# A change to a kernel

A Trainium2 kernel in raw Bass. Each change is traced through the code before it is run; then its result is given, and at the end why.

## The inputs

From the reference program:

~~~python
D_MODEL = 1024
BATCH = 1
SEQ = 256
DEPTH = 2
N_MIXERS = 2
GRID_W = 64
S5_WIDTH = D_MODEL // 2
S5_GROUP = 16
S5_STATE = 64
S5_GROUPS = S5_WIDTH // S5_GROUP
DT_MIN = 1e-3
DT_MAX = 1e-1
N_HEADS = 16
HEAD_DIM = D_MODEL // N_HEADS
WIN_ROWS_MAX = 8
WIN_COLS = 16
Q_COL_BLOCK = 16
COL_BAND = Q_COL_BLOCK + WIN_COLS
N_COL_BLOCKS = GRID_W // Q_COL_BLOCK
N_GROUPS = 4
EXPERTS_PER_GROUP = 8
TOP_K_IN_GROUP = 2
EXPERT_FF = D_MODEL // 4
PLE_DIM = 256
N_S5_LAYERS = (DEPTH + 1) // 2
N_NAT_LAYERS = DEPTH // 2
RMS_EPS = 1e-6
MASK_VALUE = -1e30
kernel_name = "hybrid_s5_natten_hmoe_encoder"
~~~

The reference program's inputs, by name, type and shape:

~~~text
x: float32 [1, 256, 1024]
p: float32 [2, 1, 256, 256]
norm_mix: float32 [2, 1024]
norm_ffn: float32 [2, 1024]
norm_ple: float32 [2, 1024]
s5_w_in: float32 [1, 1024, 512]
s5_lam_re: float32 [1, 2, 32, 64]
s5_lam_im: float32 [1, 2, 32, 64]
s5_log_dt: float32 [1, 2, 32]
s5_b_re: float32 [1, 2, 32, 64, 16]
s5_b_im: float32 [1, 2, 32, 64, 16]
s5_c_re: float32 [1, 2, 32, 16, 64]
s5_c_im: float32 [1, 2, 32, 16, 64]
s5_d: float32 [1, 512]
s5_w_out: float32 [1, 512, 2048]
nat_w_qkv: float32 [1, 1024, 3072]
nat_q_norm: float32 [1, 64]
nat_k_norm: float32 [1, 64]
nat_rpb: float32 [1, 16, 15, 31]
nat_w_o: float32 [1, 1024, 1024]
moe_w_group: float32 [2, 1024, 4]
moe_b_group: float32 [2, 4]
moe_w_expert: float32 [2, 1024, 32]
moe_b_expert: float32 [2, 32]
moe_w_gate: float32 [2, 4, 8, 1024, 256]
moe_w_up: float32 [2, 4, 8, 1024, 256]
moe_w_down: float32 [2, 4, 8, 256, 1024]
ple_w_proj: float32 [2, 256, 1024]
ple_w_gate: float32 [2, 1024, 1024]
~~~

## The kernel

This version passes the check below. Parts that the changes do not touch are left out, as marked.

~~~python
import math
from contextlib import ExitStack
import concourse.bass as bass
from concourse import mybir
F32 = mybir.dt.float32
F32R = mybir.dt.float32r
U32 = mybir.dt.uint32
I32 = mybir.dt.int32
ALU = mybir.AluOpType
ACT = mybir.ActivationFunctionType
AX = mybir.AxisListType
P = 128
D = 1024
T = 256
TT = T // P
KD = D // P
EPS = 1e-6
SG, SH, SP_ = 32, 16, 64
SW = SG * SH
L = 8
NC_ = T // L
NH, HD, GW, ROWS = 16, 64, 64, 4
WR, WC = 8, 16
MASKV = -1e30
NG, EG = 4, 8
NE = NG * EG
FF = 256
CAP = 64
GE = 4
GS = GE * CAP
NSTEP = NE // GE
MAGIC = 12582912.0
TWO_PI_HI = 6.28125
TWO_PI_LO = 2 * math.pi - 6.28125
TURN = 6.2831850
def bc(ap, axis, n):
    dims = [list(d) for d in ap.ap]
    dims.insert(axis, [0, n])
    return bass.AP(ap.tensor, ap.offset, dims)
def program(nc, I, out):
    ctx = ExitStack()
    with ctx:
        sems = {}
        def S(name):
            if name not in sems:
                sems[name] = ctx.enter_context(nc.semaphore(name))
            return sems[name]
        base = 16512
        addr = [base]
        def at(name, shape, dtype, off):
            return nc.alloc_sbuf_tensor_at(name, shape, dtype, offset=off)
        def new(name, shape, dtype=F32):
            n = 4
            for s in shape[1:]:
                n *= s
            n = (n + 31) // 32 * 32
            t = at(name, shape, dtype, addr[0])
            addr[0] += n
            return t
# ... lines 60 to 78 left out
        A_H = A0 + 8192
        hhi = at("hhi", [P, TT, D], F32R, A_H)
        hlo = at("hlo", [P, TT, D], F32R, A_H + 8192)
        A_XG = A_H + 16384
        xg = at("xg", [P, 2, GE, KD, 2, CAP], F32R, A_XG)
        hT = at("hT", [P, KD, T], F32, A_XG)
        A_HI = A_XG + 32768
        whi = at("whi", [P, 4, 2, 2 * FF], F32R, A_HI)
        wlo = at("wlo", [P, 4, 2, 2 * FF], F32R, A_HI + 16384)
        A_O = A_HI + 32768
# ... lines 89 to 91 left out
        A_S = A_O + 8192
# ... lines 93 to 96 left out
        A_W = A_S + 2048 + 4096
# ... lines 98 to 101 left out
        A_R = A_W + 5632
        RS = 6144
        assert A_R + 4 * RS * 4 <= 229368
        ring = [at(f"ring{s}", [P, RS], F32, A_R + s * RS * 4) for s in range(4)]
        PS = ctx.enter_context(nc.psum_tensor("PS", [P, 8, 512], F32))
        rpbr = nc.dram_tensor("rpbr", (NH * (2 * WR - 1), 2 * WC - 1), F32, kind="Internal").ap()
        ud = nc.dram_tensor("ud", (SW, T), F32, kind="Internal").ap()
        yd = nc.dram_tensor("yd", (SW, T), F32, kind="Internal").ap()
        def kp(w, k):
            return w.rearrange("(p k) n -> p k n", k=k)
        items = []
        def item(s, *parts):
            items.append((s, parts))
            return len(items) - 1
        IT = {}
# ... lines 117 to 121 left out
        def moe_items(i, s0):
            off_moe.append(s0)
            moe_item.append(len(items))
            for e in range(NE):
                g, j = divmod(e, EG)
                item((e + s0) % 4,
                     (0, I["moe_w_gate"][i, g, j].rearrange("(p k) n -> p (k n)", k=KD)),
                     (2048, I["moe_w_up"][i, g, j].rearrange("(p k) n -> p (k n)", k=KD)),
                     (4096, I["moe_w_down"][i, g, j].rearrange("(p k) n -> p (k n)", k=2)))
        def ple_items(i, s0):
            wg = kp(I["ple_w_gate"][i], KD)
            a = item(s0 % 4, (0, wg[:, :, 0:512]))
            b = item((s0 + 1) % 4, (0, I["ple_w_proj"][i].rearrange("(p k) n -> p (k n)", k=2)),
                     (2048, I["p"][i, 0, 0:P, :]), (2048 + 256, I["p"][i, 0, P:T, :]))
            c = item((s0 + 2) % 4, (0, wg[:, :, 512:1024]))
            return (a, b, c)
# ... lines 138 to 159 left out
        def arrived(eng, n):
            eng.wait_ge(loaded[items[n][0]], 48 * nth[n])
        def expert_loaded(i, g, jj):
            return (g + (nth[moe_item[i] + jj % GE] + jj // GE)) * 48
        UNITS = [([0], [1], [2]),
# ... lines 165 to 167 left out
        ALL_UNITS = ["weights", "selT"] + list(range(KD))
        M_FIRST = len(ALL_UNITS)
# ... lines 170 to 176 left out
        M_STEP = m_
        M_BASE = M_FIRST + M_STEP * (NSTEP - 1) + GE
        NSTEP_SEL = NSTEP + 1
        W_AT = M_POS[2][3]
        SELT_AT = M_POS[3][1]
        def use(i, g, off):
            return M_BASE * i + M_FIRST + M_STEP * g + off
        def WSLOT_M(i, g, jj):
            if isinstance(g, int) and g * GE + jj < GE:
                return M_BASE * i + 1
            return use(i, g + (jj // GE - 1), W_AT) + 1
# ... lines 188 to 190 left out
        def gain_of(n):
            if n % 3 == 2:
                return gain_hi, S("gain_hi_loaded"), 16 * (n // 3 + 1)
            return gain_s, S("gain_s_loaded"), 16 * (n // 3 * 2 + n % 3 + 1)
        O1 = A_R + RS * 4
        s5W = at("s5W", [P, 2, SG, L, SH], F32, A_XG)
        s5V = at("s5V", [P, 2, SG, L, SH], F32, A_HI)
        s5WT = at("s5WT", [P, 2, SG, P], F32, A_R + 2 * RS * 4)
        s5T = at("s5T", [P, SG, P], F32, A_R + 2 * RS * 4 + 32768)
        ct = [at(f"ct{n}", [P, SG, NC_], F32, A_O + 4096 * n) for n in range(2)]
        s5hT = at("s5hT", [P, KD, T], F32, A_H)
        uT = at("uT", [P, SW // P, L, NC_], F32, A_H)
        us = at("us", [P, SG, NC_], F32, A_H + 4096)
        ct0, ct1 = ct
        tmpD = at("tmpD", [P, SG // 2, L, SH], F32, A_R + 2 * RS * 4 + 32768)
        tmpP = at("tmpP", [P, SG // 2, L, SH], F32, A_R + 2 * RS * 4 + 40960)
        tmsk = at("tmsk", [P, 2, 4, P], F32, A_S)
        braw = at("braw", [P, 2, SG, SH], F32, A_H + 8192)
        bbar = at("bbar", [P, 2, SG, SH], F32, A_H + 8192 + 4096)
        stab = at("stab", [P, SG, NC_], F32, A_H + 8192)
        ctab = at("ctab", [P, SG, NC_], F32, A_W)
        rp = at("rp", [NH * (2 * WR - 1) // 2, 2, 2 * WC - 1], F32, A_W + 4096)
        rpf = at("rpf", [NH * (2 * WR - 1) // 2, 2, 2 * WC - 1], F32, A_W + 4352)
        dec = at("dec", [P, SG, NC_], F32, O1 + 18432)
        craw = at("craw", [P, 2, 4, 2, SP_], F32, A_R + 16384)
        cT = at("cT", [P, 2, SG, SH], F32, A_R + 16384 + 4096)
        mask = at("mask", [P, 2, P], F32, A_S + 4096)
        lam = at("lam", [SG, 2, 2, SP_], F32, O1)
        ldt = at("ldt", [SG, 2], F32, O1 + 1024)
        dtt = at("dtt", [SG, 2], F32, O1 + 1056)
        pq = at("pq", [SG, 14, 2 * SP_], F32, O1 + 1088)
        prmT = at("prmT", [P, 4, SG], F32, O1 + 8256)
        wp_i = at("wp_i", [P, L], I32, O1 + 8768)
        wp = at("wp", [P, L], F32, O1 + 8800)
        cidx_i = at("cidx_i", [P, NC_], I32, O1 + 8832)
        cidx = at("cidx", [P, NC_], F32, O1 + 8960)
        t32 = at("t32", [P, 4, SG], F32, O1 + 9088)
        pw = at("pw", [P, 8, SG, L], F32, O1 + 9600)
        sc = [at(f"sc{n}", [P, SG, NC_], F32, A_XG + 4096 * n) for n in range(8)]
        yT = [at(f"yT{n}", [P, SW // P, T], F32, A_XG + 4096 * n) for n in range(5)]
        glu = [at(f"glu{n}", [P, 512], F32, A_XG + 20480 + 2048 * n) for n in range(2)]
        RX = A_XG + 16384
        wr = at("wr", [P, KD, NG + NE], F32, A_W + 4096)
        rbias = at("rbias", [P, NG + NE], F32, A_W + 5248)
        gl = at("gl", [P, TT, 8], F32, RX + 1312)
        el = at("el", [P, TT, NE], F32, RX + 1376)
        gmx = at("gmx", [P, TT, 8], F32, RX + 1632)
        gix = at("gix", [P, TT, 8], U32, RX + 1696)
# ... lines 239 to 291 left out
        NOV = 3 * NE
        def overflow(eng, i, body, first=None, last=None):
            eng.wait_ge(S("many_ready"), i + 1)
            with eng.If(eng.value_load(many[0:1, 0:1], min_val=0, max_val=2 * T) > 0):
                if first:
                    first()
                with eng.Fori(0, NOV) as n:
                    body(n)
                if last:
                    last()
        SB = (0, 1, 6)
        def seq(eng, sem):
            n = [0]
            def link(ins):
                n[0] += 1
                ins.then_inc(sem, 1)
                eng.wait_ge(sem, n[0])
            return link
        NB = 4
        @block.sync
        def _(sp):
            def load(n):
                s, parts = items[n]
                if prev[n] is not None:
                    name, value = done[prev[n]]
                    sp.wait_ge(S(name), value)
                for j, (c, src) in enumerate(parts):
                    w = 1
                    for m in src.shape[1:]:
                        w *= m
                    dst = ring[s][:, c:c + w]
                    if len(src.shape) == 3:
                        dst = dst.rearrange("p (k n) -> p k n", k=src.shape[1])
                    sp.dma_start(dst, src).then_inc(loaded[s], 48 - 16 * (len(parts) - 1) if j == 0 else 16)
            sp.dma_start(x[:, :, :], I["x"][0].rearrange("(a p) d -> p a d", p=P)).then_inc(S("x_loaded"), 16)
            load(IT["w_in"])
            sp.wait_ge(S("uT_half"), 2)
            sp.dma_start(ud.rearrange("(k p) t -> p k t", p=P),
                         uT[:, :, :, :].rearrange("p k s c -> p k (s c)")).then_inc(S("ud_written"), 16)
            sp.wait_ge(S("ud_written"), 16)
            uv = ud.rearrange("(g h) (s c) -> s h g c", h=SH, s=L)
            for s in range(L):
                sp.dma_start(us[SH * s:SH * s + SH, :, :], uv[s]).then_inc(S("us_loaded"), 16)
            load(IT["w_out"][0])
            sp.wait_ge(S("dec_ready"), 1)
            sp.wait_ge(S("s5V_re"), 2)
            load(IT["w_out"][1])
            yv = yd.rearrange("(g h) (s c) -> s h g c", h=SH, s=L)
            sp.wait_ge(S("ys_half"), 2)
            for s in range(L):
                sp.dma_start(yv[s], sc[6][SH * s:SH * s + SH, :, :]).then_inc(S("yd_written"), 16)
            sp.wait_ge(S("yd_written"), 16 * L)
            sp.dma_start(yT[0][:, :, :], yd.rearrange("(k p) t -> p k t", p=P)).then_inc(S("yT_loaded"), 16)
            for i in range(2):
                m0 = moe_item[i]
                for e in range(GE):
                    load(m0 + e)
                wviews = [I["moe_w_gate"][i].rearrange("g j (p k) n -> p (g j) (k n)", k=KD),
                          I["moe_w_up"][i].rearrange("g j (p k) n -> p (g j) (k n)", k=KD),
                          I["moe_w_down"][i].rearrange("g j (p k) n -> p (g j) (k n)", k=2)]
                with sp.Fori(1, NSTEP) as g:
                    for j in range(GE):
                        s = items[m0 + j][0]
                        sp.wait_ge(S("d_done"), g * GE + (NE * i + j - GE + 1))
                        for c, w in enumerate(wviews):
                            sp.dma_start(ring[s][:, 2048 * c:2048 * c + 2048],
                                         w[:, bass.ds(g * GE + j, 1), :].rearrange("p e n -> p (e n)"))\
                                .then_inc(loaded[s], 16)
                def more(n):
                    sp.wait_ge(S(f"ov_free{i}"), n + 1)
                    e = n % NE
                    for c, w in enumerate(wviews):
                        sp.dma_start(ring[s_ov][:, 2048 * c:2048 * c + 2048],
                                     w[:, bass.ds(e, 1), :].rearrange("p e n -> p (e n)"))\
                            .then_inc(S(f"ov_loaded{i}"), 16)
                s_ov = items[m0][0]
                sp.wait_ge(S("d_done"), NE * (i + 1))
                overflow(sp, i, more, lambda: sp.sem_inc(S(f"ov_free{i}"), 1),
                         lambda: sp.wait_ge(S(f"ov_free{i}"), NOV + 1))
                for n in IT["ple"][i]:
                    load(n)
                if i == 0:
                    for n in IT["qkv"] + IT["wo"]:
                        load(n)
            sp.wait_ge(S("x_out"), 1)
            sp.dma_start(out[0].rearrange("(a p) d -> p a d", p=P), x[:, :, :]).then_inc(S("stored"), 16)
            sp.wait_ge(S("stored"), 16)
        @block.gpsimd
        def _(pool):
# ... lines 381 to 412 left out
            def norm_pow(n):
                pool.wait_ge(S("ms_ready"), n + 1)
                pool.tensor_tensor(rstd[:, 0:TT], ms[:, 0:TT], mhalf[:, 0:TT], ALU.pow).then_inc(S("rstd_ready"), 1)
# ... lines 416 to 420 left out
            norm_pow(0)
            pool.wait_ge(S("cT_ready"), 2)
            pool.wait_ge(S("pw_ready"), 1)
            for q in range(2):
# ... lines 425 to 427 left out
                pool.tensor_tensor(s5V[:, 0, g0], s5V[:, 0, g0], tmpP[:, :, :, :], ALU.add)\
                    .then_inc(S("s5V_re"), 1)
                pool.wait_ge(S("s5V_re"), q + 1)
            pool.wait_ge(S("rpbr_written"), 16)
            norm_pow(1)
            norm_pow(2)
            norm_pow(3)
            for part in range(2):
# ... lines 436 to 449 left out
                for hh in range(hp):
                    b = bias[part][:, hh].rearrange("p a r c -> p (a r) c")
                    pool.tensor_tensor(b, b, bc(negh[:, ::-1], 1, TT * ROWS), ALU.add).then_inc(S("bias_ready"), 1)
                if part == 0:
                    for t in range(TT):
# ... lines 455 to 460 left out
        def _(ac):
            link = seq(ac, S("act_own"))
            def load_gain(n):
                dst, sem, _ = gain_of(n)
                ac.dma_start(dst[:, :], bc(gains[n], 0, P)).then_inc(sem, 16)
            def load_router(i):
                ac.dma_start(wr[:, :, 0:NG], kp(I["moe_w_group"][i], KD)).then_inc(S("router_loaded"), 16)
                ac.dma_start(wr[:, :, NG:], kp(I["moe_w_expert"][i], KD)).then_inc(S("router_loaded"), 16)
                ac.dma_start(rbias[:, 0:NG], bc(I["moe_b_group"][i], 0, P)).then_inc(S("router_loaded"), 16)
                ac.dma_start(rbias[:, NG:], bc(I["moe_b_expert"][i], 0, P)).then_inc(S("router_loaded"), 16)
            ac.dma_start(lam[:, 0], I["s5_lam_re"][0].rearrange("d g p -> g d p")).then_inc(S("lam_loaded"), 16)
            ac.dma_start(lam[:, 1], I["s5_lam_im"][0].rearrange("d g p -> g d p")).then_inc(S("lam_loaded"), 16)
            ac.dma_start(ldt[:, :], I["s5_log_dt"][0].rearrange("d g -> g d"), allow_slow_non_contiguous=True).then_inc(S("lam_loaded"), 16)
            for c, nm in enumerate(("s5_c_re", "s5_c_im")):
                for d in range(2):
# ... lines 476 to 481 left out
            load_gain(0)
            ac.dma_start(dskip[:, :], I["s5_d"][0].rearrange("(k p) -> p k", p=P), allow_slow_non_contiguous=True).then_inc(S("d_loaded"), 16)
            def norm_sq(n):
                if n == 0:
                    ac.wait_ge(S("x_loaded"), 16)
                else:
                    ac.wait_ge(S("x_ready"), n)
                for t in range(TT):
                    ac.activation(h[:, t, :], x[:, t, :], ACT.Square, accum_out=ss[:, t:t + 1])\
                        .then_inc(S("ss_ready"), 1)
            def norm_evict(n, dst):
                for kq in range(2):
                    ac.wait_ge(S("h_T"), 2 * n + kq + 1)
                    ac.activation(dst[:, 4 * kq:4 * kq + 4, 0:P], PS[:, NB + kq, :].rearrange("p (k t) -> p k t", k=4),
                                  ACT.Copy).then_inc(S("hT_a"), 1)
# ... lines 497 to 502 left out
            for c in range(2):
                ac.wait_ge(S("c_T"), c + 1)
                ac.activation(cT[:, c], PS[:, 1 + c, :].rearrange("p (g h) -> p g h", h=SH), ACT.Copy)\
                    .then_inc(S("cT_ready"), 1)
            ac.wait_ge(S("phase_ready"), 1)
            ac.activation(pw[:, 3], pw[:, 0], ACT.Exp)
            ac.activation(pw[:, 4], pw[:, 0], ACT.Exp, scale=-1.0)
            ac.activation(t32[:, 1], prmT[:, 0], ACT.Exp, scale=float(L))
            ac.activation(pw[:, 5], pw[:, 1], ACT.Sin, scale=TURN)
            ac.activation(pw[:, 6], pw[:, 2], ACT.Sin, scale=TURN).then_inc(S("powx_ready"), 1)
            norm_sq(0)
            norm_evict(0, s5hT)
# ... lines 515 to 517 left out
            for b in range(2):
                ac.activation(uT[:, 2 * b:2 * b + 2].rearrange("p k s c -> p k s c"),
                              PS[:, 4 + b, :].rearrange("p (k c s) -> p k s c", k=2, s=L), ACT.Copy)\
                    .then_inc(S("uT_half"), 1)
            for n in range(SG // 2):
                ac.wait_ge(S("W_T"), n + 1)
                ac.activation(s5WT[:, :, 2 * n:2 * n + 2, :].rearrange("p r g n -> p g r n"),
                              PS[:, 2 + n % 2, :].rearrange("p (g r n) -> p g r n", g=2, r=2), ACT.Copy)\
                    .then_inc(S("WT_ready"), 1)
            ac.wait_ge(S("cphase_ready"), 1)
            ac.activation(stab[:, :, :], ct0[:, :, :], ACT.Sin, scale=TURN)
            ac.activation(ctab[:, :, :], ct1[:, :, :], ACT.Sin, scale=TURN).then_inc(S("ctab_ready"), 1)
            ac.wait_ge(S("y_done"), 1)
            for b in range(2):
                ac.activation(sc[6][:, 16 * b:16 * b + 16, :], PS[:, 2 + b, :].rearrange("p (g c) -> p g c", c=NC_),
                              ACT.Copy).then_inc(S("ys_half"), 1)
            load_gain(1)
            ac.wait_ge(S("inner_ready"), 1)
            ac.activation(yT[3][:, :, :], yT[2][:, :, :], ACT.Tanh, scale=math.sqrt(2 / math.pi))\
                .then_inc(S("tanh_ready"), 1)
            for n in range(4):
                ac.wait_ge(S("glu_done"), n + 1)
                if n >= 2:
                    ac.wait_ge(S("glu_used"), n - 1)
                ac.activation(glu[n % 2][:, :], PS[:, 5 + 2 * (n % 2), :], ACT.Sigmoid).then_inc(S("sig_ready"), 1)
            def evict(m, dst, src):
                ac.wait_ge(S("m_written"), m + 1)
                ac.activation(dst, src, ACT.Copy).then_inc(S("m_evicted"), 1)
            def chunk(i, g, jj, c):
                n = 4 * NE * i + 4 * GE * g + 4 * jj + c
                s = items[moe_item[i] + jj % GE][0]
                if c == 0:
                    ac.wait_ge(loaded[s], expert_loaded(i, g, jj))
                if not (isinstance(n, int) and n < 4):
                    ac.wait_ge(S("split_used"), n - 3)
                r = ring[s][:, 0:4096].rearrange("p (u n) -> p u n", u=2)[:, :, 512 * c:512 * c + 512]
                ac.activation(whi[:, c].rearrange("p k (u f) -> p u k f", u=2),
                              r.rearrange("p u (k f) -> p u k f", k=2), ACT.Copy).then_inc(S("hi_ready"), 1)
            def fold(i, e):
                ac.wait_ge(S("split_used"), (NE * i + e) * 4 + 4)
                ac.activation(flo[:, :], PS[64:P, 0, :], ACT.Copy).then_inc(S("flo_ready"), 1)
            def silu(i, e):
                ac.wait_ge(S("gu_ready"), NE * i + e + 1)
                ac.activation(act[:, :], gu[:, 0:FF], ACT.Silu).then_inc(S("silu_ready"), 1)
            def units(par, lst, m):
                for n, u in enumerate(lst):
                    if u == "selT":
                        evict(m + n, selT[:, par].rearrange("p a t -> p (a t)"), PS[:, 1, :])
                    elif u == "weights":
                        evict(m + n, wslot[0:64, par, :], PS[0:64, 1, 0:GE])
                    else:
                        evict(m + n, xg[:, par, :, u].rearrange("p e c j -> p c e j"),
                              PS[:, 1, :].rearrange("p (c e j) -> p c e j", c=2, e=GE))
# ... lines 571 to 576 left out
                def part(n):
                    if not last:
                        units(1 - par, UNITS[j][n], use(i, g, M_POS[j][n + 1]))
# ... lines 580 to 632 left out
            def moe_more(i):
                def more(n):
                    name = lambda what: S(f"ov_{what}{i}")
                    ac.wait_ge(name("gu"), n + 1)
                    ac.activation(slu[:, :], PS[0:CAP, 2, 0:FF], ACT.Silu).then_inc(name("silu"), 1)
                overflow(ac, i, more)
# ... lines 639 to 700 left out
        def _(ve):
# ... lines 702 to 705 left out
            def norm_scale(n):
                ve.wait_ge(S("ss_ready"), TT * (n + 1))
                ts(ms[:, 0:TT], ss[:, 0:TT], 1.0 / D, EPS, ALU.mult, ALU.add).then_inc(S("ms_ready"), 1)
                gain, sem, value = gain_of(n)
                ve.wait_ge(sem, value)
                ve.wait_ge(S("rstd_ready"), n + 1)
                for t in range(TT):
                    stt(h[:, t, :], x[:, t, :], rstd[:, t:t + 1], gain[:, :], ALU.mult, ALU.mult)\
                        .then_inc(S("h_ready"), 1)
            def norm_evict(n, dst):
                for kq in range(2):
                    ve.wait_ge(S("h_T2"), 2 * n + kq + 1)
                    ve.tensor_copy(dst[:, 4 * kq:4 * kq + 4, P:T],
                                   PS[:, NB + 2 + kq, :].rearrange("p (k t) -> p k t", k=4)).then_inc(S("hT_d"), 1)
# ... lines 720 to 730 left out
            link(stt(v[4], v[3], -1.0, v[3], ALU.mult, ALU.min))
            ts(v[4], v[4], math.pi / 2, None, ALU.add).then_inc(S("ang_ready"), 1)
            re, im = lam[:, 0], lam[:, 1]
            link(tt(v[10], re, re, ALU.mult))
# ... lines 735 to 748 left out
            link(tt(v[12], v[12], v[10], ALU.mult))
            ts(v[2], v[3], 1 / (2 * math.pi), None, ALU.mult).then_inc(S("coef_ready"), 1)
            ve.wait_ge(S("prm_T"), 1)
            link(ve.tensor_copy(prmT[:, :, :].rearrange("p a g -> p (a g)"), PS[:, 0, 0:4 * SG]))
            ve.wait_ge(S("consts"), 1)
            link(tt(pw[:, 0], bc(prmT[:, 0, :], 2, L), bc(wp[:, :], 1, SG), ALU.mult))
            link(tt(pw[:, 1], bc(prmT[:, 1, :], 2, L), bc(wp[:, :], 1, SG), ALU.mult))
            def turns(ph, quarter):
                link(ts(quarter, ph, MAGIC, None, ALU.add))
                link(ts(quarter, quarter, MAGIC, None, ALU.subtract))
                link(tt(ph, ph, quarter, ALU.subtract))
                link(stt(quarter, ph, -1.0, ph, ALU.mult, ALU.min))
                return ts(quarter, quarter, 0.25, None, ALU.add)
            turns(pw[:, 1], pw[:, 2]).then_inc(S("phase_ready"), 1)
            ve.wait_ge(S("b_loaded"), 64)
            cr, ci = bc(prmT[:, 2, :], 2, SH), bc(prmT[:, 3, :], 2, SH)
# ... lines 765 to 774 left out
            link(tt(pw[:, 2], pw[:, 4], pw[:, 6], ALU.mult))
            tt(pw[:, 7], pw[:, 4], pw[:, 5], ALU.mult).then_inc(S("pw_ready"), 1)
            norm_scale(0)
            norm_evict(0, s5hT)
            ve.wait_ge(S("pw_ready"), 1)
            td = tmpD[:, :, :, :]
            for q in range(2):
                gg = slice(16 * q, 16 * q + 16)
                br, bi = bc(bbar[:, 0, gg], 2, L), bc(bbar[:, 1, gg], 2, L)
                pr_, pi = bc(pw[:, 0, gg], 3, SH), bc(pw[:, 1, gg], 3, SH)
                link(tt(s5W[:, 0, gg], br, pr_, ALU.mult))
                link(tt(td, bi, pi, ALU.mult))
                link(tt(s5W[:, 0, gg], s5W[:, 0, gg], td, ALU.subtract))
                link(tt(s5W[:, 1, gg], br, pi, ALU.mult))
                link(tt(td, bi, pr_, ALU.mult))
                tt(s5W[:, 1, gg], s5W[:, 1, gg], td, ALU.add).then_inc(S("s5W_half"), 1)
                ve.wait_ge(S("s5W_half"), q + 1)
            ve.wait_ge(S("cT_ready"), 2)
            for q in range(2):
                gg = slice(16 * q, 16 * q + 16)
                link(tt(s5V[:, 1, gg], bc(cT[:, 0, gg], 2, L), bc(pw[:, 7, gg], 3, SH), ALU.mult))
                link(tt(td, bc(cT[:, 1, gg], 2, L), bc(pw[:, 2, gg], 3, SH), ALU.mult))
                tt(s5V[:, 1, gg], s5V[:, 1, gg], td, ALU.subtract).then_inc(S("s5V_im"), 1)
                ve.wait_ge(S("s5V_im"), q + 1)
            t8, t8n = t32[:, 2], t32[:, 3]
            link(ts(t8, prmT[:, 1, :], float(L), None, ALU.mult))
            link(ts(t8n, t8, MAGIC, None, ALU.add))
            link(ts(t8n, t8n, MAGIC, None, ALU.subtract))
            link(tt(t8, t8, t8n, ALU.subtract))
            link(tt(ct0[:, :, :], bc(t8, 2, NC_), bc(cidx[:, :], 1, SG), ALU.mult))
            turns(ct0[:, :, :], ct1[:, :, :]).then_inc(S("cphase_ready"), 1)
            link(ve.tensor_copy(dec[:, :, :], bc(t32[:, 1], 2, NC_)))
            ve.memset(dec[0:64, :, NC_ - 1:NC_], 0.0)
            ve.memset(dec[64:P, :, 0:1], 0.0).then_inc(S("dec_ready"), 1)
            ve.wait_ge(S("dec_ready"), 1)
            for n in range(SG // 4):
                ve.wait_ge(S("T_done"), 2 * n + 2)
                for d in range(2):
                    dn = tt(tmsk[:, d], PS[:, 2 * (n % 2) + d, :].rearrange("p (g n) -> p g n", g=4),
                            bc(mask[:, d, :], 1, 4), ALU.mult)
                link(dn)
                tt(s5T[:, 4 * n:4 * n + 4, :], tmsk[:, 0], tmsk[:, 1], ALU.add).then_inc(S("s5T_ready"), 1)
                ve.wait_ge(S("s5T_ready"), n + 1)
            ve.wait_ge(S("ctab_ready"), 1)
            ve.wait_ge(S("v_done"), 1)
            vr = PS[:, 4:6, :].rearrange("p b (g c) -> p (b g) c", c=NC_)
            vi = PS[:, 6:8, :].rearrange("p b (g c) -> p (b g) c", c=NC_)
            C_, S_ = ctab[:, :, :], stab[:, :, :]
            mr, mi, qr, qi, sr, si, ta, tb = [sc[n][:, :, :] for n in range(8)]
            link(tt(mr, vr, C_, ALU.mult))
            link(tt(ta, vi, S_, ALU.mult))
            link(tt(mi, vi, C_, ALU.mult))
            link(tt(tb, vr, S_, ALU.mult))
            link(tt(mr, mr, ta, ALU.add))
            link(tt(mi, mi, tb, ALU.subtract))
            N = SG * NC_
            fl = [sc[n][:, :, :].rearrange("p g c -> p (g c)") for n in range(4)]
            df = dec[:, :, :].rearrange("p g c -> p (g c)")
            for q in (2, 3):
                ve.memset(fl[q][0:64, 0:1], 0.0)
                link(ve.memset(fl[q][64:P, N - 1:N], 0.0))
            for m, q in ((0, 2), (1, 3)):
                link(ve.tensor_tensor_scan(fl[q][0:64, 1:N], fl[m][0:64, 0:N - 1], df[0:64, 0:N - 1], 0.0,
                                           ALU.add, ALU.mult))
                link(ve.tensor_tensor_scan(fl[q][64:P, N - 2::-1], fl[m][64:P, N - 1:0:-1], df[64:P, N - 1:0:-1],
                                           0.0, ALU.add, ALU.mult))
            link(tt(sr, qr, C_, ALU.mult))
            link(tt(ta, qi, S_, ALU.mult))
            link(tt(si, qr, S_, ALU.mult))
            link(tt(tb, qi, C_, ALU.mult))
            tt(sr, sr, ta, ALU.subtract).then_inc(S("S_ready"), 1)
            tt(si, si, tb, ALU.add).then_inc(S("S_ready"), 1)
            ve.wait_ge(S("yT_loaded"), 16)
            ve.wait_ge(S("d_loaded"), 16)
            uf = uT[:, :, :, :].rearrange("p k s c -> p k (s c)")
            for k in range(4):
                link(stt(yT[1][:, k, :], uf[:, k, :], dskip[:, k:k + 1], yT[0][:, k, :], ALU.mult, ALU.add))
            y1, y2, y3, y4 = [yT[n][:, :, :] for n in (1, 2, 3, 4)]
            link(tt(y2, y1, y1, ALU.mult))
            link(ts(y2, y2, 0.044715, 1.0, ALU.mult, ALU.add))
            tt(y2, y2, y1, ALU.mult).then_inc(S("inner_ready"), 1)
            ve.wait_ge(S("tanh_ready"), 1)
# ... lines 857 to 868 left out
            def route(i):
# ... lines 870 to 891 left out
                link(ts(ngm[:, :], gmx[:, :, 0], -1.0, None, ALU.mult))
                tt(dlt[:, :], emx[:, :, 1], emx[:, :, 0], ALU.subtract).then_inc(S("top_ready"), 1)
                for j in range(2):
                    for t in range(TT):
# ... lines 896 to 916 left out
            def select(i, q):
# ... lines 918 to 930 left out
                ve.wait_ge(S("sel_own"), n * 5 + 4)
                ts(slot[:, :, :], slot[:, :, :], -float(GS), None, ALU.add).then_inc(S("sel_own"), 1)
                ve.wait_ge(S("sel_own"), n * 5 + 5)
            def chunk(i, g, jj, c):
                n = 4 * NE * i + 4 * GE * g + 4 * jj + c
                s = items[moe_item[i] + jj % GE][0]
                ve.wait_ge(S("hi_ready"), n + 1)
                r = ring[s][:, 0:4096].rearrange("p (u n) -> p u n", u=2)[:, :, 512 * c:512 * c + 512]
                tt(wlo[:, c].rearrange("p k (u f) -> p u k f", u=2), r.rearrange("p u (k f) -> p u k f", k=2),
                   whi[:, c].bitcast(F32).rearrange("p k (u f) -> p u k f", u=2), ALU.subtract)\
                    .then_inc(S("lo_ready"), 1)
            def gather_sum(i, e):
                ve.wait_ge(S("flo_ready"), NE * i + e + 1)
                tt(gu[:, :], PS[0:64, 0, :], flo[:, :], ALU.add).then_inc(S("gu_ready"), 1)
            def gate(i, g, par, jj):
                n = NE * i + GE * g + jj
                ve.wait_ge(S("silu_ready"), n + 1)
                ve.wait_ge(S("gu_ready"), n + 1)
                if jj % GE == 0:
                    ve.wait_ge(S("m_evicted"), WSLOT_M(i, g, jj))
                stt(act[:, :], act[:, :], wslot[0:64, (par + jj // GE) % 2, jj % GE:jj % GE + 1], gu[:, FF:2 * FF],
                    ALU.mult, ALU.mult).then_inc(S("act_ready"), 1)
# ... lines 953 to 976 left out
            def moe(i):
# ... lines 978 to 981 left out
                for t in range(TT):
                    ve.wait_ge(S("hhi_ready"), TT * i + t + 1)
                    tt(hlo[:, t, :], h[:, t, :], hhi[:, t, :].bitcast(F32), ALU.subtract).then_inc(S("hlo_ready"), 1)
                route(i)
                select(i, 0)
# ... lines 987 to 989 left out
                ve.wait_ge(S("past_done"), i + 1)
                ts(many[:, :], PS[0:1, 3, 0:1], 1.0, None, ALU.min).then_inc(S("many_ready"), 1)
                chunk(i, 0, 1, 0)
                chunk(i, 0, 1, 1)
# ... lines 994 to 1012 left out
                def more(n):
                    name = lambda what: S(f"ov_{what}{i}")
                    for j in range(2):
# ... lines 1016 to 1022 left out
                        ve.wait_ge(name("own"), n * 5 + 2 * j + 2)
                    ts(slot[:, :, :], slot[:, :, :], -float(CAP), None, ALU.add).then_inc(name("own"), 1)
                    ve.wait_ge(name("own"), n * 5 + 5)
                    ve.sem_inc(name("sel"), 1)
# ... lines 1027 to 1067 left out
            def qkv_evict(n):
                ve.wait_ge(S("qkv_done"), n + 1)
                w = n // 2
                dst = qk[:, 1, 8 * w:8 * w + 8, :].rearrange("p a d -> p (a d)") if w < 4 else \
                    vt[:, 1, 512 * (w - 4):512 * (w - 4) + 512]
                ve.tensor_copy(dst, PS[:, n % 4, :]).then_inc(S("qkv_d"), 1)
# ... lines 1074 to 1082 left out
            for t in range(TT):
                ve.wait_ge(S("qrs_ready"), t + 1)
                tt(qk[:, t], qk[:, t], bc(qrs[:, t, :], 2, HD), ALU.mult).then_inc(S("qkn_ready"), 1)
            ve.wait_ge(S("qkw_loaded"), 64)
            for t in range(TT):
                for n in range(2):
                    ve.wait_ge(S("k_T"), 2 * t + n + 1)
                    ts(kT[:, 4 * n:4 * n + 4, P * t:P * t + P], PS[:, 6 + n, :].rearrange("p (a t) -> p a t", a=4),
                       qkw[:, 1:2], None, ALU.mult).then_inc(S("kT_ready"), 1)
            def scores(a):
                b = a % 4
                ve.wait_ge(S("bias_ready"), a + 1)
                ve.wait_ge(S("s_done"), a + 1)
                if a >= 4:
                    ve.wait_ge(S("prob_T"), a - 3)
                bi_ = bias[a // (NH // 2)][:, a % (NH // 2)].rearrange("p t r c -> p (t r) c")
                tt(prob[:, b].rearrange("p t (r c) -> p (t r) c", r=ROWS),
                   PS[:, SB[a % 3], :].rearrange("p (r c) -> p r c", c=GW), bi_[:, :, ::-1], ALU.add)\
                    .then_inc(S("sb_ready"), 1)
                ve.wait_ge(S("sb_ready"), a + 1)
                ve.tensor_reduce(mx[:, b, :], prob[:, b], AX.X, ALU.max, negate=True).then_inc(S("mx_ready"), 1)
            def normalise(a):
                b = a % 4
                ve.wait_ge(S("exp_ready"), TT * (a + 1))
                link(ve.reciprocal(rr[:, b, :], rs[:, b, :]))
                for t in range(TT):
                    ts(prob[:, b, t, :], prob[:, b, t, :], rr[:, b, t:t + 1], None, ALU.mult)\
                        .then_inc(S("prob_ready"), 1)
            def out_evict(a):
                ve.wait_ge(S("pv_done"), a + 2)
                ve.tensor_copy(oT[:, a // 2, :], PS[:, 4 + (a // 2) % 2, 0:T]).then_inc(S("oT_ready"), 1)
# ... lines 1114 to 1131 left out
        def _(pe):
            mm = pe.matmul
            def norm_T(n):
                for t in range(TT):
                    pe.wait_ge(S("h_ready"), TT * n + t + 1)
                    for kq in range(2):
                        for k in range(4):
                            ins = pe.transpose(PS[:, NB + 2 * t + kq, P * k:P * k + P], h[:, t, 4 * kq + k::KD],
                                               ident[:, :])
                        ins.then_inc(S("h_T2") if t else S("h_T"), 1)
                pe.wait_ge(S("hT_a"), 2 * n + 2)
                pe.wait_ge(S("hT_d"), 2 * n + 2)
# ... lines 1144 to 1163 left out
            for n in range(SG // 2):
                pe.wait_ge(S("s5W_half"), n // (SG // 4) + 1)
                if n >= 2:
                    pe.wait_ge(S("WT_ready"), n - 1)
                else:
                    pe.wait_ge(S("cT_ready"), 2)
                for gg in range(2):
                    for c in range(2):
                        o_ = 256 * gg + 128 * c
                        ins = pe.transpose(PS[:, 2 + n % 2, o_:o_ + P],
                                           s5W[:, c, 2 * n + gg].rearrange("p l h -> p (l h)"), ident[:, :])
                ins.then_inc(S("W_T"), 1)
            for n in range(SG // 4):
                pe.wait_ge(S("s5V_re"), n // (SG // 8) + 1)
                pe.wait_ge(S("s5V_im"), n // (SG // 8) + 1)
                if n >= 2:
                    pe.wait_ge(S("s5T_ready"), n - 1)
                if n == 1:
                    pe.wait_ge(S("WT_ready"), SG // 2)
                for gg in range(4):
                    for d in range(2):
                        hf = slice(64 * d, 64 * d + 64)
                        for c in range(2):
                            ins = mm(PS[:, 2 * (n % 2) + d, P * gg:P * gg + P],
                                     s5W[hf, c, 4 * n + gg].rearrange("p l h -> p (l h)"),
                                     s5V[hf, c, 4 * n + gg].rearrange("p l h -> p (l h)"), start=c == 0, stop=c == 1)
                        if gg == 3:
                            ins.then_inc(S("T_done"), 1)
            pe.wait_ge(S("us_loaded"), 16 * L)
            pe.wait_ge(S("WT_ready"), SG // 2)
            pe.wait_ge(S("uT_half"), 2)
            for c in range(2):
                for g in range(SG):
                    ins = mm(PS[:, 4 + 2 * c + g // 16, NC_ * (g % 16):NC_ * (g % 16) + NC_], s5WT[:, c, g, :],
                             us[:, g, :], start=True, stop=True)
            ins.then_inc(S("v_done"), 1)
            pe.wait_ge(S("s5T_ready"), SG // 4)
            pe.wait_ge(S("S_ready"), 2)
            for g in range(SG):
                o_ = PS[:, 2 + g // 16, NC_ * (g % 16):NC_ * (g % 16) + NC_]
                mm(o_, s5T[:, g, :], us[:, g, :], start=True, stop=False)
                mm(o_, s5V[:, 0, g].rearrange("p l h -> p (l h)"), sc[4][:, g, :], start=False, stop=False)
                ins = mm(o_, s5V[:, 1, g].rearrange("p l h -> p (l h)"), sc[5][:, g, :], start=False, stop=True)
            ins.then_inc(S("y_done"), 1)
            pe.wait_ge(S("gelu_ready"), 1)
            arrived(pe, IT["w_out"][0])
            arrived(pe, IT["w_out"][1])
            for n in range(4):
                t, c = divmod(n, 2)
                if n >= 2:
                    pe.wait_ge(S("glu_used"), n - 1)
                for w in range(2):
# ... lines 1216 to 1220 left out
            def gather_up(i, g, par, jj, c0, c1):
                n = NE * i + GE * g + jj
                if c0 == 0 and not (isinstance(n, int) and n == 0):
                    pe.wait_ge(S("gu_ready"), n)
                p_ = (par + jj // GE) % 2
                for c in range(c0, c1):
                    pe.wait_ge(S("lo_ready"), n * 4 + c + 1)
                    for k in range(2):
                        for w, w_half in enumerate((wlo, whi)):
                            ins = mm(PS[:, 0, :], xg[:, p_, jj % GE, 2 * c + k].rearrange("p c j -> p (c j)"),
                                     w_half[:, c, k, :], start=(c, k, w) == (0, 0, 0), stop=(c, k, w) == (3, 1, 1))
                    ins.then_inc(S("split_used"), 1)
            def bank1(m):
                if not (isinstance(m, int) and m == 0):
                    pe.wait_ge(S("m_evicted"), m)
# ... lines 1236 to 1256 left out
            def down(i, g, j, n, s):
                rows = slice(CAP * (j % 2), CAP * (j % 2) + CAP)
                wd = ring[s][:, 4096:6144].rearrange("p (k n) -> p k n", k=2)
                for k in range(2):
                    ins = mm(PS[rows, 2 + n, :], actT[:, k, :], wd[:, k, 512 * n:512 * n + 512],
                             start=k == 0, stop=k == 1)
                return ins
            def combine(i, pair, spar, pr_, first, last):
                for n in range(2):
                    pe.wait_ge(S("olo_ready"), pair * 2 + n + 1)
                    for t in range(TT):
                        for w, o_half in enumerate((ohi, olo)):
                            ins = mm(PS[:, 4 + 2 * t + n, :], selT[:, spar, pr_, P * t:P * t + P],
                                     o_half[:, 512 * n:512 * n + 512], start=first and w == 0, stop=last and w == 1)
                ins.then_inc(S("comb_done"), 1)
# ... lines 1272 to 1276 left out
                def part(n):
                    if not last:
                        units(i, g + 1, 1 - par, UNITS[j][n], use(i, g, M_POS[j][n + 1]))
# ... lines 1280 to 1302 left out
            def moe(i):
# ... lines 1304 to 1312 left out
                mm(PS[:, 0, NE:2 * NE], ones[:, :], msk[:, 0], start=True, stop=False)
                mm(PS[:, 0, NE:2 * NE], tri[:, :], msk[:, 1], start=False, stop=True).then_inc(S("pos_done"), 1)
                pe.wait_ge(S("hhi_ready"), TT * (i + 1))
                pe.wait_ge(S("hlo_ready"), TT * (i + 1))
                units(i, 0, 0, ALL_UNITS, M_BASE * i)
                pe.wait_ge(S("m_evicted"), M_BASE * i + M_FIRST)
                pe.wait_ge(S("past_ready"), i + 1)
                mm(PS[0:1, 3, 0:1], past[:, :], ones[:, 0:1], start=True, stop=True).then_inc(S("past_done"), 1)
                gather_up(i, 0, 0, 0, 0, 4)
                for j in range(GE):
# ... lines 1323 to 1428 left out
            def scores(a):
                if a >= 3:
                    pe.wait_ge(S("sb_ready"), a - 2)
                r = slice(64 * (a % 2), 64 * (a % 2) + 64)
                for t in range(TT):
                    ins = mm(PS[:, SB[a % 3], T * t:T * t + T], qT[r, a // 2, P * t:P * t + P], kT[r, a // 2, :],
                             start=True, stop=True)
                ins.then_inc(S("s_done"), 1)
            def prob_T(a):
                pe.wait_ge(S("prob_ready"), TT * (a + 1))
                if a >= 2:
                    pe.wait_ge(S("probT_ready"), a - 1)
                for kt in range(2):
                    for t in range(TT):
                        ins = pe.transpose(PS[:, 2 + a % 2, T * kt + P * t:T * kt + P * t + P],
                                           prob[:, a % 4, t, P * kt:P * kt + P], ident[:, :])
                ins.then_inc(S("prob_T"), 1)
            def values(a):
                pe.wait_ge(S("probT_ready"), a + 1)
                if a >= 4 and a % 2 == 0:
                    pe.wait_ge(S("oT_ready"), a // 2 - 1)
                r = slice(64 * (a % 2), 64 * (a % 2) + 64)
                for kt in range(2):
                    ins = mm(PS[r, 4 + (a // 2) % 2, 0:T], vt[:, kt, HD * a:HD * a + HD], probT[:, a % 2, kt, :],
                             start=kt == 0, stop=kt == 1)
                ins.then_inc(S("pv_done"), 1)
# ... lines 1455 to 1474 left out
_INS = ["x", "p", "norm_mix", "norm_ffn", "norm_ple", "s5_w_in", "s5_lam_re", "s5_lam_im", "s5_log_dt",
# ... lines 1476 to 1478 left out
def kernel(**inputs):
# ... lines 1480 to 1484 left out
    for name in _INS:
        a = np.ascontiguousarray(inputs[name])
        arrays[f"in_{name}"] = a
        views[name] = nc.dram_tensor(f"in_{name}", a.shape, mybir.dt.from_np(a.dtype), kind="ExternalInput").ap()
    out = nc.dram_tensor("out_0", (1, T, D), F32, kind="ExternalOutput").ap()
# ... lines 1490 to 1493 left out
~~~

## The check

Each version is built for the chip and then run in the instruction-level simulator with its race detector on. The run must end, and the outputs must be finite and agree with the reference within bounds. A version can fail by a data race, a semaphore race, a deadlock, NaN or inf, wrong values, a read of memory that it has not written, or a refusal by the build. The simulator fills memory that was never written with NaN and refuses most reads of bytes that still belong to an earlier tile. The race detector takes semaphore waits and drains, with what follows from them, as order. Queue order serves between TensorE's matmuls and transposes, except in the row-tile case below; on another engine it does not order a compute instruction's write after an earlier compute instruction's read, whatever the distance. It also counts as data races, when nothing orders them, two engines on one PSUM bank and 32-partition quadrant, reads included; two matmuls from different row tiles of one tiling mode into one bank and quadrant; and two Pool instructions in which different Q7 cores both read or both write the same 16 partitions, the cores being counted from each operand's start partition. A wait on an engine's compute instruction covers its earlier compute instructions. Most reads of SBUF or PSUM bytes last written under another tensor's name are refused, padding included.

## Change 1, to the kernel above

~~~diff
--- before.py
+++ after.py
@@ -211,7 +211,7 @@
         ctab = at("ctab", [P, SG, NC_], F32, A_W)
         rp = at("rp", [NH * (2 * WR - 1) // 2, 2, 2 * WC - 1], F32, A_W + 4096)
         rpf = at("rpf", [NH * (2 * WR - 1) // 2, 2, 2 * WC - 1], F32, A_W + 4352)
-        dec = at("dec", [P, SG, NC_], F32, O1 + 18432)
+        dec = at("dec", [P, SG, NC_], F32, O1 + 16384)
         craw = at("craw", [P, 2, 4, 2, SP_], F32, A_R + 16384)
         cT = at("cT", [P, 2, SG, SH], F32, A_R + 16384 + 4096)
         mask = at("mask", [P, 2, P], F32, A_S + 4096)
@@ -226,7 +226,9 @@
         cidx = at("cidx", [P, NC_], F32, O1 + 8960)
         t32 = at("t32", [P, 4, SG], F32, O1 + 9088)
         pw = at("pw", [P, 8, SG, L], F32, O1 + 9600)
-        sc = [at(f"sc{n}", [P, SG, NC_], F32, A_XG + 4096 * n) for n in range(8)]
+        sc = [at(f"sc{n}", [P, SG, NC_], F32, a_) for n, a_ in
+              enumerate((A_R + 16384, A_R + 20480, A_O, A_O + 4096, A_H + 12288, O1 + 20480))]
+        ys = at("ys", [P, SG, NC_], F32, A_XG + 24576)
         yT = [at(f"yT{n}", [P, SW // P, T], F32, A_XG + 4096 * n) for n in range(5)]
         glu = [at(f"glu{n}", [P, 512], F32, A_XG + 20480 + 2048 * n) for n in range(2)]
         RX = A_XG + 16384
@@ -335,11 +337,12 @@
             load(IT["w_out"][0])
             sp.wait_ge(S("dec_ready"), 1)
             sp.wait_ge(S("s5V_re"), 2)
+            sp.wait_ge(S("s5V_im"), 2)
             load(IT["w_out"][1])
             yv = yd.rearrange("(g h) (s c) -> s h g c", h=SH, s=L)
             sp.wait_ge(S("ys_half"), 2)
             for s in range(L):
-                sp.dma_start(yv[s], sc[6][SH * s:SH * s + SH, :, :]).then_inc(S("yd_written"), 16)
+                sp.dma_start(yv[s], ys[SH * s:SH * s + SH, :, :]).then_inc(S("yd_written"), 16)
             sp.wait_ge(S("yd_written"), 16 * L)
             sp.dma_start(yT[0][:, :, :], yd.rearrange("(k p) t -> p k t", p=P)).then_inc(S("yT_loaded"), 16)
             for i in range(2):
@@ -529,7 +532,7 @@
             ac.activation(ctab[:, :, :], ct1[:, :, :], ACT.Sin, scale=TURN).then_inc(S("ctab_ready"), 1)
             ac.wait_ge(S("y_done"), 1)
             for b in range(2):
-                ac.activation(sc[6][:, 16 * b:16 * b + 16, :], PS[:, 2 + b, :].rearrange("p (g c) -> p g c", c=NC_),
+                ac.activation(ys[:, 16 * b:16 * b + 16, :], PS[:, 2 + b, :].rearrange("p (g c) -> p g c", c=NC_),
                               ACT.Copy).then_inc(S("ys_half"), 1)
             load_gain(1)
             ac.wait_ge(S("inner_ready"), 1)
@@ -789,6 +792,13 @@
                 link(tt(td, bi, pr_, ALU.mult))
                 tt(s5W[:, 1, gg], s5W[:, 1, gg], td, ALU.add).then_inc(S("s5W_half"), 1)
                 ve.wait_ge(S("s5W_half"), q + 1)
+            t8, t8n = t32[:, 2], t32[:, 3]
+            link(ts(t8, prmT[:, 1, :], float(L), None, ALU.mult))
+            link(ts(t8n, t8, MAGIC, None, ALU.add))
+            link(ts(t8n, t8n, MAGIC, None, ALU.subtract))
+            link(tt(t8, t8, t8n, ALU.subtract))
+            link(tt(ct0[:, :, :], bc(t8, 2, NC_), bc(cidx[:, :], 1, SG), ALU.mult))
+            turns(ct0[:, :, :], ct1[:, :, :]).then_inc(S("cphase_ready"), 1)
             ve.wait_ge(S("cT_ready"), 2)
             for q in range(2):
                 gg = slice(16 * q, 16 * q + 16)
@@ -796,18 +806,12 @@
                 link(tt(td, bc(cT[:, 1, gg], 2, L), bc(pw[:, 2, gg], 3, SH), ALU.mult))
                 tt(s5V[:, 1, gg], s5V[:, 1, gg], td, ALU.subtract).then_inc(S("s5V_im"), 1)
                 ve.wait_ge(S("s5V_im"), q + 1)
-            t8, t8n = t32[:, 2], t32[:, 3]
-            link(ts(t8, prmT[:, 1, :], float(L), None, ALU.mult))
-            link(ts(t8n, t8, MAGIC, None, ALU.add))
-            link(ts(t8n, t8n, MAGIC, None, ALU.subtract))
-            link(tt(t8, t8, t8n, ALU.subtract))
-            link(tt(ct0[:, :, :], bc(t8, 2, NC_), bc(cidx[:, :], 1, SG), ALU.mult))
-            turns(ct0[:, :, :], ct1[:, :, :]).then_inc(S("cphase_ready"), 1)
+            ve.wait_ge(S("s5V_re"), 2)
             link(ve.tensor_copy(dec[:, :, :], bc(t32[:, 1], 2, NC_)))
             ve.memset(dec[0:64, :, NC_ - 1:NC_], 0.0)
             ve.memset(dec[64:P, :, 0:1], 0.0).then_inc(S("dec_ready"), 1)
             ve.wait_ge(S("dec_ready"), 1)
-            for n in range(SG // 4):
+            def mask_T(n):
                 ve.wait_ge(S("T_done"), 2 * n + 2)
                 for d in range(2):
                     dn = tt(tmsk[:, d], PS[:, 2 * (n % 2) + d, :].rearrange("p (g n) -> p g n", g=4),
@@ -820,13 +824,15 @@
             vr = PS[:, 4:6, :].rearrange("p b (g c) -> p (b g) c", c=NC_)
             vi = PS[:, 6:8, :].rearrange("p b (g c) -> p (b g) c", c=NC_)
             C_, S_ = ctab[:, :, :], stab[:, :, :]
-            mr, mi, qr, qi, sr, si, ta, tb = [sc[n][:, :, :] for n in range(8)]
+            mr, mi, qr, qi, ta, tb = [sc[n][:, :, :] for n in range(6)]
+            sr, si = mr, mi
             link(tt(mr, vr, C_, ALU.mult))
             link(tt(ta, vi, S_, ALU.mult))
             link(tt(mi, vi, C_, ALU.mult))
             link(tt(tb, vr, S_, ALU.mult))
             link(tt(mr, mr, ta, ALU.add))
             link(tt(mi, mi, tb, ALU.subtract))
+            mask_T(0)
             N = SG * NC_
             fl = [sc[n][:, :, :].rearrange("p g c -> p (g c)") for n in range(4)]
             df = dec[:, :, :].rearrange("p g c -> p (g c)")
@@ -838,12 +844,15 @@
                                            ALU.add, ALU.mult))
                 link(ve.tensor_tensor_scan(fl[q][64:P, N - 2::-1], fl[m][64:P, N - 1:0:-1], df[64:P, N - 1:0:-1],
                                            0.0, ALU.add, ALU.mult))
+                mask_T(1 + m)
             link(tt(sr, qr, C_, ALU.mult))
             link(tt(ta, qi, S_, ALU.mult))
             link(tt(si, qr, S_, ALU.mult))
             link(tt(tb, qi, C_, ALU.mult))
             tt(sr, sr, ta, ALU.subtract).then_inc(S("S_ready"), 1)
             tt(si, si, tb, ALU.add).then_inc(S("S_ready"), 1)
+            for n in range(3, SG // 4):
+                mask_T(n)
             ve.wait_ge(S("yT_loaded"), 16)
             ve.wait_ge(S("d_loaded"), 16)
             uf = uT[:, :, :, :].rearrange("p k s c -> p k (s c)")
@@ -1173,6 +1182,14 @@
                         ins = pe.transpose(PS[:, 2 + n % 2, o_:o_ + P],
                                            s5W[:, c, 2 * n + gg].rearrange("p l h -> p (l h)"), ident[:, :])
                 ins.then_inc(S("W_T"), 1)
+            pe.wait_ge(S("us_loaded"), 16 * L)
+            pe.wait_ge(S("WT_ready"), SG // 2)
+            pe.wait_ge(S("uT_half"), 2)
+            for c in range(2):
+                for g in range(SG):
+                    ins = mm(PS[:, 4 + 2 * c + g // 16, NC_ * (g % 16):NC_ * (g % 16) + NC_], s5WT[:, c, g, :],
+                             us[:, g, :], start=True, stop=True)
+            ins.then_inc(S("v_done"), 1)
             for n in range(SG // 4):
                 pe.wait_ge(S("s5V_re"), n // (SG // 8) + 1)
                 pe.wait_ge(S("s5V_im"), n // (SG // 8) + 1)
@@ -1189,21 +1206,13 @@
                                      s5V[hf, c, 4 * n + gg].rearrange("p l h -> p (l h)"), start=c == 0, stop=c == 1)
                         if gg == 3:
                             ins.then_inc(S("T_done"), 1)
-            pe.wait_ge(S("us_loaded"), 16 * L)
-            pe.wait_ge(S("WT_ready"), SG // 2)
-            pe.wait_ge(S("uT_half"), 2)
-            for c in range(2):
-                for g in range(SG):
-                    ins = mm(PS[:, 4 + 2 * c + g // 16, NC_ * (g % 16):NC_ * (g % 16) + NC_], s5WT[:, c, g, :],
-                             us[:, g, :], start=True, stop=True)
-            ins.then_inc(S("v_done"), 1)
             pe.wait_ge(S("s5T_ready"), SG // 4)
             pe.wait_ge(S("S_ready"), 2)
             for g in range(SG):
                 o_ = PS[:, 2 + g // 16, NC_ * (g % 16):NC_ * (g % 16) + NC_]
                 mm(o_, s5T[:, g, :], us[:, g, :], start=True, stop=False)
-                mm(o_, s5V[:, 0, g].rearrange("p l h -> p (l h)"), sc[4][:, g, :], start=False, stop=False)
-                ins = mm(o_, s5V[:, 1, g].rearrange("p l h -> p (l h)"), sc[5][:, g, :], start=False, stop=True)
+                mm(o_, s5V[:, 0, g].rearrange("p l h -> p (l h)"), sc[0][:, g, :], start=False, stop=False)
+                ins = mm(o_, s5V[:, 1, g].rearrange("p l h -> p (l h)"), sc[1][:, g, :], start=False, stop=True)
             ins.then_inc(S("y_done"), 1)
             pe.wait_ge(S("gelu_ready"), 1)
             arrived(pe, IT["w_out"][0])
~~~

### Trace

1. The diff in order.
- `dec` moves from O1+18432 to O1+16384.
- `sc` shrinks to six tensors: A_R+16384, A_R+20480, A_O, A_O+4096, A_H+12288, O1+20480. `ys` is new at A_XG+24576.
- SP adds a wait on `s5V_im` >= 2 before `load(IT["w_out"][1])`, and its `yv` store reads `ys`.
- ScalarE writes `ys` instead of `sc[6]`.
- VectorE's `cphase_ready` block moves ahead of the `s5V_im` loop. A wait on `s5V_re` >= 2 precedes `dec`.
- The mask loop becomes `mask_T(n)`, called for 0, then 1 and 2 inside the scans, then 3 to 7 at the end. `sr, si = mr, mi`.
- TensorE runs the `v` matmuls (banks 4 to 7) before the T matmuls (banks 0 to 3), and y reads `sc[0]` and `sc[1]`.

2. `dec`. The slot stride RS*4 is 24576, and O1 is the start of ring 1. `pw` holds 8*32*8*4 = 8192 bytes from O1+9600 to O1+17792, 1024 per index. `dec` at O1+16384..20480 therefore covers the tail of `pw[:, 6]` and all of `pw[:, 7]`. Can a reader of `pw` still be running? VectorE reads `pw[:, 7]` and `pw[:, 2]` for `s5V[:, 1]`, and the loop ends with `ve.wait_ge(S("s5V_im"), q + 1)`, q = 1. Pool's last instruction for q = 1 raises `s5V_re` to 2, and the wait covers its earlier ones. ScalarE's `pw[:, 6]` result is consumed before `pw_ready`. The new `ve.wait_ge(S("s5V_re"), 2)` stands before the copy to `dec`, which orders the overlap.

3. The ring loads. Could `load(IT["w_out"][1])` strike `dec` or `sc5`? The item definitions are left out. The GLU has four products of 512 columns in each half, over 512 rows, which suggests 4096 floats, or 16384 bytes, per item. In slot 1 that ends at O1+16384, exactly where `dec` begins; `sc5` at O1+20480..24576 ends at the slot end. What lies below (`t32`, `pw`, `cidx`) is last read before `dec_ready`, `s5V_re` = 2 and `s5V_im` = 2, all awaited by SP. In slot 0 `sc0` and `sc1` begin at byte 16384, the place where `craw` and `cT` already lived. No printed line shows a strike.

4. `sc0` and `sc1`, bytes of `craw` and `cT` (4096 each). `craw` goes through TensorE to banks 1 and 2, evicted to `cT` with `cT_ready`. `cT` is read by VectorE (closed by `s5V_im`) and by Pool (closed by the same `s5V_re` wait). `mr` and `mi` are first written after both, and wholly, so later reads find the `sc` names.

5. `sc2`, `sc3` on `ct0`, `ct1`. ScalarE reads those for `stab` and `ctab`; `ctab_ready` is on the second activation and covers the first, and `ve.wait_ge(S("ctab_ready"), 1)` precedes the memsets. Are `qr`, `qi` fully written? On rows 0 to 63 element 0 by memset and 1..N-1 by scan; on rows 64 to 127 element N-1 by memset and N-2 down to 0 by scan. Yes.

6. `sc4` on `bbar` (A_H+12288..16384). The readers printed are VectorE's `s5W` products, finished by `s5W_half` = 2. `stab` ends at A_H+12288, so `ta` does not touch it. `us` ends at A_H+8192.

7. The `cphase_ready` block placed early. Its inputs are `prmT` and `cidx` (after `consts`), and `t32[:, 2]`, `t32[:, 3]`. `turns` links all its steps but the last, which raises `cphase_ready`. ScalarE reaches that wait only after 16 W_T evictions, which need `s5W_half` = 2, so `stab` over `braw` comes after the B products. `ctab` at A_W has no other printed user at this time; some layout lines there are left out.

8. TensorE's new order. The `v` block took its waits with it: `us_loaded` 128, `WT_ready` 16, `uT_half` 2. Bank 4 and 5 were read by ScalarE for `uT`, hence the last wait; banks 6 and 7 were evicted before `hT_d` 2, awaited in `norm_T`. T writes banks 0 to 3, so VectorE's reads of `vr`, `vi` in banks 4 to 7 meet no TensorE write. The PSUM page of the Trainium skill says collisions go by bank and quadrant, and these are different banks.

9. Is there a cycle? T n=0 and n=1 need only `s5V` and `WT_ready`. T n=2 needs `s5T_ready` 1, from `mask_T(0)`, which stands after `v_done`; `v_done` now precedes T on TensorE. `mask_T(1)` waits for `T_done` 4, `mask_T(2)` for 6: T n=2 has been released by then. T n=3 needs `s5T_ready` 2, T n=7 needs 6; `mask_T(3)`..`mask_T(7)` wait for 8..16. `T_done` is raised twice per n, at gg = 3 for d = 0 and 1. Y waits for `s5T_ready` 8 and `S_ready` 2. For `us_loaded`, SP issues those DMAs before it waits for `dec_ready`; `dec_ready` needs Pool's `s5V_re`, which in the printed lines needs `cT_ready`, `pw_ready` and `norm_pow(0)`. No cycle.

10. `mask_T` itself. `dn` is linked after both masked products, and the d = 0 one is earlier on the engine. The `s5T_ready` wait closes each call, so the next call may rewrite `tmsk`. The T matmul that reuses a bank pair, n+2, waits for `s5T_ready` n+1. `s5T` covers `tmpD` and `tmpP`, both retired by `s5V_im` 2 and `s5V_re` 2. The `ctab_ready` and `v_done` waits remain outside the function by indentation.

11. `sr` on `mr`. Is `mr` still read when `tt(sr, qr, C_, ...)` writes? Its last readers are the two scans with m = 0, each linked; for `mi` the two with m = 1, likewise. `ta` and `tb` are linked before the two `S_ready` instructions. TensorE then reads `sc[0]` and `sc[1]` after `S_ready` 2, and nobody rewrites these bytes before `y_done`: the MoE loads follow `yd_written` on SP, hence `ys_half` 2 and `y_done`. By then the scans' reads of `dec` and all use of `sc5` are done too, since `S_ready` precedes y.

12. `ys` lies inside `s5W` (A_XG..+32768). `s5W` is read by the W transposes and T matmuls, earlier on TensorE than the instruction that raises `y_done`; ScalarE waits for that. SP waits for `ys_half` 2 before reading all partitions. `yT` ends at A_XG+20480 and `glu` at 24576, both below `ys`. `yT[0]` arrives after `yd_written`, so after the last T read. Every old index (`sc[4]`, `sc[5]`, `sc[6]`) printed has been renamed.

13. Arithmetic: values are the same products and scans, only placed elsewhere. `vr` and `vi` are PSUM with the second operand in SBUF, unchanged in form, and start partitions of every moved operand are 0, or 64 for the backward half, as `dec` and `fl` share them.

14. Weighing. The riskiest new access is the `dec` copy over the end of `pw`, with `mi` over `cT`; `ve.wait_ge(S("s5V_re"), 2)` orders Pool's reads and the `s5V_im` wait VectorE's own. The remaining doubt is the left-out layout and item sizes. The forecast is that the version passes.

Verdict before the run: it passes the check (chance of passing: 90 in 100).

### Result

The version passed the check.

## Why change 1 passed

A near version failed with a data race:

~~~text
RaceCondition: Single-core race (core 0)
READ(pw_120) without proper synchronization with prior op WRITE(ring1_84) that updates slot_loaded1 to 48, but this READ only waited on slot_loaded1 >= 0. The prior op is SDMA packets on HWDGE queue of SP (qSPDynamicHW) engines 0,1,2,3,4,5,6,7,8,9,10,11,12,13,14,15 (#12 on engine 0).
Prior Instruction I-216 :  SP DMACopy wait:S[s5V_re]>=2 out=[dt.float32@ring1_84_set:[[6144, 128], [1024, 4], [1, 1024]]] in=[dt.float32@in_s5_w_out_set+1024:[[2048, 128], [262144, 4], [1, 1024]]] queue=qSPDynamicHW mode=Copy oob_is_err=True cce_op=AluOpType.bypass single_packet=False ant_dge_precooked=True  update:S[slot_loaded1]+=48
[cut]
~~~

From that version to this one (the hunks that bear on the fault; 5 others are left out):

~~~diff
--- before.py
+++ after.py
@@ -336,9 +338,10 @@
             sp.wait_ge(S("dec_ready"), 1)
             sp.wait_ge(S("s5V_re"), 2)
+            sp.wait_ge(S("s5V_im"), 2)
             load(IT["w_out"][1])
             yv = yd.rearrange("(g h) (s c) -> s h g c", h=SH, s=L)
             sp.wait_ge(S("ys_half"), 2)
             for s in range(L):
-                sp.dma_start(yv[s], sc[6][SH * s:SH * s + SH, :, :]).then_inc(S("yd_written"), 16)
+                sp.dma_start(yv[s], ys[SH * s:SH * s + SH, :, :]).then_inc(S("yd_written"), 16)
             sp.wait_ge(S("yd_written"), 16 * L)
             sp.dma_start(yT[0][:, :, :], yd.rearrange("(k p) t -> p k t", p=P)).then_inc(S("yT_loaded"), 16)
@@ -797,8 +800,4 @@
             link(tt(ct0[:, :, :], bc(t8, 2, NC_), bc(cidx[:, :], 1, SG), ALU.mult))
             turns(ct0[:, :, :], ct1[:, :, :]).then_inc(S("cphase_ready"), 1)
-            link(ve.tensor_copy(dec[:, :, :], bc(t32[:, 1], 2, NC_)))
-            ve.memset(dec[0:64, :, NC_ - 1:NC_], 0.0)
-            ve.memset(dec[64:P, :, 0:1], 0.0).then_inc(S("dec_ready"), 1)
-            ve.wait_ge(S("dec_ready"), 1)
             ve.wait_ge(S("cT_ready"), 2)
             for q in range(2):
@@ -808,4 +807,9 @@
                 tt(s5V[:, 1, gg], s5V[:, 1, gg], td, ALU.subtract).then_inc(S("s5V_im"), 1)
                 ve.wait_ge(S("s5V_im"), q + 1)
+            ve.wait_ge(S("s5V_re"), 2)
+            link(ve.tensor_copy(dec[:, :, :], bc(t32[:, 1], 2, NC_)))
+            ve.memset(dec[0:64, :, NC_ - 1:NC_], 0.0)
+            ve.memset(dec[64:P, :, 0:1], 0.0).then_inc(S("dec_ready"), 1)
+            ve.wait_ge(S("dec_ready"), 1)
             def mask_T(n):
                 ve.wait_ge(S("T_done"), 2 * n + 2)
~~~

The change is safe where it could most easily have broken: `load(IT["w_out"][1])` writes ring 1, the bytes where `pw` lies. The message gives the size as `[1024, 4], [1, 1024]`, which is 4096 floats, so the load fills O1 to O1+16384. `pw` runs from O1+9600 to O1+17792. VectorE still reads `pw[:, 2]` (O1+11648 to O1+12672) for `s5V[:, 1]`.

In the near version the `dec` block, with `dec_ready`, stood before that loop. SP waited for `dec_ready` and for Pool's `s5V_re`, and neither covers the later VectorE reads. The detector reported a read of `pw_120` against that DMA. The reading instruction is cut, so `pw[:, 2]` is the likely one.

Here two lines order the pair. `dec_ready` is raised after `ve.wait_ge(S("s5V_im"), q + 1)`, and SP also has `sp.wait_ge(S("s5V_im"), 2)`. By the code either one is enough. In the first passing kernel the position of `dec_ready` after the loop did this work.

`dec` now also overlaps `pw[:, 6]` and `pw[:, 7]`, and `ve.wait_ge(S("s5V_re"), 2)` holds its copy behind Pool. The deciding rule comes from the message and the check: a DMA over bytes another engine reads needs a semaphore wait after that read.

On a chip. No chip run of this version is shown, and a pass in the simulator leaves that open.

The trace in hindsight. The forecast was right. Step 3 decided it: it placed the end of the load at O1+16384 and required `s5V_im` = 2 and `dec_ready` for the readers of `pw` below. Step 3's item size was a guess from left-out item lines; the message's 4 by 1024 floats confirms it. It did not note that `dec_ready`, which this change leaves after the loop, alone already orders the reads. Step 9 rested in part on Pool lines that are left out, and step 7 on unseen layout; the pass settles both for this simulator run.

To carry over. When a signal such as `dec_ready` gates a DMA into reused bytes, and the block raising it is moved, list every reader of those bytes that the signal used to cover and check that one of the DMA's waits still follows each.
